# A change to a kernel

A Trainium2 kernel in raw Bass. Each change is traced through the code before it is run; then its result is given, and at the end why.

## The inputs

From the reference program:

~~~python
D_MODEL = 1024
BATCH = 1
SEQ = 256
DEPTH = 1
CHUNK = 64
N_HEADS_A = 16
HEAD_A = D_MODEL // N_HEADS_A
WIDTH_A = N_HEADS_A * HEAD_A
D_DECAY_LORA = 64
D_AAA_LORA = 64
D_GATE_LORA = 160
GN_EPS = 64e-5
SPLITS_A = (WIDTH_A, WIDTH_A, WIDTH_A, D_DECAY_LORA, D_AAA_LORA, D_GATE_LORA)
COLS_A = sum(SPLITS_A)
GMLP_CHUNK = 2 * CHUNK
N_GROUPS_B = 8
GROUP_B = 128
WIDTH_B = N_GROUPS_B * GROUP_B
LN_EPS = 1e-5
N_BRANCHES = 2
IN_COLS = COLS_A + 2 * WIDTH_B + N_BRANCHES * D_MODEL
N_EXPERTS = 32
TOP_K = 4
D_FF_EXPERT = D_MODEL
SWIGLU_LIMIT = 7.0
SWIGLU_ALPHA = 1.702
MOE_BLOCK = 128
RMS_EPS = 1e-5
kernel_name = "hybrid_rwkv7_gmlp_gated_moe_block"
_drawn_inputs = setup_inputs
def setup_inputs(seed: int = 0) -> dict:
    key = jax.random.key(seed)
    ks = jax.random.split(key, 32)
    L, D = DEPTH, D_MODEL
    f32 = jnp.float32
    def nrm(k, shape, scale):
        return jax.random.normal(k, shape, f32) * scale
    return {
        "x": jax.random.normal(ks[0], (BATCH, SEQ, D), f32),
        "norm1_g": 1.0 + nrm(ks[1], (L, D), 0.05),
        "w_in": nrm(ks[2], (L, D, IN_COLS), D ** -0.5),
        "b_gate": nrm(ks[3], (L, N_BRANCHES * D), 0.1),
        "time_mix": jax.random.uniform(ks[4], (L, COLS_A), f32),
        "w_decay_up": nrm(ks[5], (L, D_DECAY_LORA, WIDTH_A), D_DECAY_LORA ** -0.5),
        "w0": jax.random.uniform(ks[6], (L, WIDTH_A), f32, minval=-5.0, maxval=-1.0),
        "a_up": nrm(ks[7], (L, D_AAA_LORA, WIDTH_A), D_AAA_LORA ** -0.5),
        "a0": nrm(ks[8], (L, WIDTH_A), 0.1),
        "g_up": nrm(ks[9], (L, D_GATE_LORA, WIDTH_A), D_GATE_LORA ** -0.5),
        "k_k": 0.85 + nrm(ks[10], (L, WIDTH_A), 0.05),
        "k_a": 1.0 + nrm(ks[11], (L, WIDTH_A), 0.05),
        "r_k": nrm(ks[12], (L, WIDTH_A), 0.1),
        "gn_w": 1.0 + nrm(ks[13], (L, WIDTH_A), 0.05),
        "gn_b": nrm(ks[14], (L, WIDTH_A), 0.02),
        "ln_v_g": 1.0 + nrm(ks[15], (L, WIDTH_B), 0.05),
        "ln_v_b": nrm(ks[16], (L, WIDTH_B), 0.02),
        "w_spatial": nrm(ks[17], (L, N_GROUPS_B, GMLP_CHUNK, GMLP_CHUNK), GMLP_CHUNK ** -0.5),
        "b_spatial": 1.0 + nrm(ks[18], (L, N_GROUPS_B, GMLP_CHUNK), 0.1),
        "w_out": nrm(ks[19], (L, D, D), D ** -0.5),
        "norm2_g": 1.0 + nrm(ks[20], (L, D), 0.05),
        "w_router": nrm(ks[21], (L, D, N_EXPERTS), D ** -0.5),
        "b_router": nrm(ks[22], (L, N_EXPERTS), 0.01),
        "w_gate_up": nrm(ks[23], (L, N_EXPERTS, D, 2 * D_FF_EXPERT), D ** -0.5),
        "b_gate_up": nrm(ks[24], (L, N_EXPERTS, 2 * D_FF_EXPERT), 0.02),
        "w_down": nrm(ks[25], (L, N_EXPERTS, D_FF_EXPERT, D), D_FF_EXPERT ** -0.5),
        "b_down": nrm(ks[26], (L, N_EXPERTS, D), 0.02),
        "norm_f_g": 1.0 + nrm(ks[27], (D,), 0.05),
    }
def setup_inputs(seed=0):
    import zlib
    import numpy as np
    out = dict(_drawn_inputs(seed))
    spreads = {}
    factors = {'a0': 2.706, 'gn_b': 3.046, 'ln_v_b': 4.28, 'b_gate_up': 5.598, 'b_down': 6.461}
    for name, (base, spread) in spreads.items():
        noise = np.random.default_rng([zlib.crc32(name.encode()), seed]).standard_normal(out[name].shape)
        drawn = base * np.exp(spread * noise) if base else spread * noise
        out[name] = __import__('jax').numpy.asarray(drawn.astype(out[name].dtype))
    for name, factor in factors.items():
        out[name] = (out[name] * factor).astype(out[name].dtype)
    return out
~~~

## The kernel

This version passes the check below. Parts that the changes do not touch are left out, as marked.

~~~python
import numpy as np
import concourse.bass as bass
from concourse import mybir
from contextlib import ExitStack
T, D = 256, 1024
P = 128
KT = D // P
TB = T // P
HEADS, HD = 16, 64
CH = 64
NCH = T // CH
PAIRS = HEADS * NCH
# ... lines 13 to 17 left out
EXPERTS, TOPK = 32, 4
FF = D
SLOTS = 64
# ... lines 21 to 23 left out
VEC, VROWS = {}, 0
# ... lines 25 to 56 left out
def build(nc, cst, x, norm1_g, w_in, b_gate, time_mix, w_decay_up, w0, a_up, a0, g_up, k_k, k_a, r_k,
# ... lines 58 to 61 left out
    V, S, G, E = nc.vector, nc.scalar, nc.gpsimd, nc.tensor
    MUL, ADD, SUB = ALU.mult, ALU.add, ALU.subtract
    ctx = ExitStack()
    with ctx:
        KB = 1024
# ... lines 67 to 84 left out
        xacc = keep.take("xacc", TB * D)
        small = keep.take("small", 512)
# ... lines 87 to 101 left out
        FRONT = QREG + 2304
# ... lines 103 to 147 left out
        HALF = D // 2
# ... lines 149 to 156 left out
        ysl = at("ysl", FRONT + 28 * KB, HALF)
# ... lines 158 to 167 left out
        gc = m4.take("gc", HALF)
        acts = gc
        oht = [m4.take("oht0", T), at("oht1", FRONT + 23 * KB, T)]
        nf = at("nf", FRONT + 41 * KB, D)
        m4 = Map(QREG + 24 * KB, FRONT + 23 * KB)
        lg, el, mask, posm, gate = (m4.take(n, TB * EXPERTS) for n in ("lg", "el", "mask", "posm", "gate"))
        m4 = Map(FRONT + 61 * KB, END)
        uc, sgm = (m4.take(n, HALF) for n in ("uc", "sgm"))
        og = [m4.take(f"og{b}", TB * P) for b in range(2)]
        aT = m4.take("aT", HALF)
        npass = m4.take("npass", 8, i32)
        def C(name, rows=slice(0, P)):
            a, n = CST[name]
            return cs_[rows, a:a + n]
        def vcol(name, i=0):
            return vec[:, VEC[name][0] + i:VEC[name][0] + i + 1]
        scr_a = nc.dram_tensor("scr_a", [P, 32, 32], fp32).ap()
        scr_x = nc.dram_tensor("scr_x", [P, 32, 32], fp32).ap()
        ps = ctx.enter_context(nc.psum_tensor("ps", [P, 8 * 512], fp32))
        def bank(b, lo=0, n=512, parts=slice(0, P)):
            return ps[parts, 512 * b + lo:512 * b + lo + n]
        def sem(name):
            return ctx.enter_context(nc.semaphore(name))
        misc = [sem(f"misc_loaded{i}") for i in range(2)]
# ... lines 192 to 206 stand in the diff
            def __init__(self, eng):
                self.eng, self.n = eng, {}
            def __call__(self, name):
                self.n[name] = self.n.get(name, 0) + 1
                self.eng.wait_ge(sm[name], self.n[name])
        class Chain:
            def __init__(self, eng, s):
                self.eng, self.s, self.n = eng, s, 0
            def __call__(self, ins):
# ... lines 216 to 227 left out
        f_loads = [c0 + 2 * P * i for c0 in (U0, G0 + D, G0) for i in range(4)]
# ... lines 229 to 268 left out
        PIECES = EXPERTS * 6 + 1
        FILLS = [len(range(slot, PIECES, RING)) for slot in range(RING)]
        def gu_piece(e, i):
            return i if e == 0 else 6 * e - 2 + i
        def dn_pieces(e):
            first = 6 * e + 8 if e < EXPERTS - 1 else PIECES - 3
            if e < EXPERTS - 1:
                return [(first, 0, range(4)), (first + 1, 1, range(4))]
            return [(first, 0, range(4)), (first + 1, 1, range(2)), (first + 2, 1, range(2, 4))]
# ... lines 278 to 281 left out
        def more_passes(eng, one_pass):
            with eng.register("more_passes") as count:
                def read_count():
                    eng.wait_ge(sm["npass_ready"], 1)
                    eng.reg_load(count, npass[0:1, 0:1])
                one_pass(0, read_count)
                with eng.If_ne(count, 1):
                    last = eng.value_load(npass[0:1, 0:1], min_val=1, max_val=T // SLOTS)
                    with eng.Fori(1, last) as p:
                        one_pass(p)
# ... lines 292 to 297 stand in the diff
        @block.sync
        def _(sp):
            w_in_v = w_in[0].rearrange("(k p) n -> p k n", p=P)
            sp.dma_start(xacc[:, 0:D], x[0, 0:P, :]).then_inc(x_in, 16)
            sp.dma_start(xacc[:, D:2 * D], x[0, P:T, :]).then_inc(x_in, 16)
            sp.dma_start(cs_[:, :], cst).then_inc(misc[0], 16)
            sp.wait_ge(sm["zeroed"], 1)
            for name, src in (("w0", w0[0]), ("a0", a0[0]), ("k_k", k_k[0]), ("k_a", k_a[0]), ("r_k", r_k[0])):
                r = VEC[name][0]
                sp.dma_start(vrow[r:r + KT, :], src.rearrange("(r p) -> r p", p=P)).then_inc(sm["rows_in"], 16)
            for n, (c0, w) in enumerate(a_cols):
                if n >= 8:
                    sp.wait_ge(sm["proj_done"], n - 7)
                sp.dma_start(unit(n % 8).rearrange("p (k n) -> p k n", k=KT)[:, :, 0:w], w_in_v[:, :, c0:c0 + w]).then_inc(unit_sem("a", n), 16)
            for n in range(2):
                sp.wait_ge(sm["proj_done"], NA - 3 if n == 0 else NA)
                sp.dma_start(unit(4 - 4 * n, 4).rearrange("p (k n) -> p k n", k=KT), w_in_v[:, :, V0 + 512 * n:V0 + 512 * (n + 1)]).then_inc(unit_sem("v", n), 16)
            for j, c0 in enumerate(f_loads):
                if j < 4:
                    sp.wait_ge(sm["pv_done"], 2 * (j // 2) + 2)
                else:
                    sp.wait_ge(sm["f_done"], 2 * (j - 4) + 2)
                sp.dma_start(unit((2 * j + 4) % 8, 2).rearrange("p (k n) -> p k n", k=KT), w_in_v[:, :, c0:c0 + 2 * P]).then_inc(unit_sem("f", j), 16)
            for k in range(KT):
                sp.wait_ge(sm["f_done"], 2 * (8 + k // 2) + 2)
                sp.dma_start(unit((k + 4) % 8), w_out[0, k * P:(k + 1) * P, :]).then_inc(unit_sem("o", k), 16)
# ... lines 324 to 330 left out
            assert len(pieces) == PIECES
            def load(n):
                lo = 2 * D * (n == PIECES - 1)
                sp.dma_start(ring[slot_of(n)][:, lo:lo + pieces[n].shape[-1]], pieces[n]).then_inc(ring_full[slot_of(n)], 16)
            for n in range(3):
                sp.wait_ge(sm["y_done"], n + 2)
# ... lines 337 to 339 left out
            sp.wait_ge(sm["m_ready"], KT * NCH)
            load(5)
            load(6)
            sp.wait_ge(sm["out_done"], 2 * TB)
            for n in range(7, RING):
                load(n)
            def weights(p, read_count=None):
                for n in range(RING if read_count is not None else 0, PIECES):
                    if read_count is not None and n == PIECES // 2:
                        read_count()
                    before = n - RING if n >= RING else n + RING * (FILLS[n] - 1) - PIECES
# ... lines 351 to 362 stand in the diff
            pool.wait_ge(sm["zeroed"], 1)
            def rows(name, src):
                r = VEC[name][0]
                pool.dma_start(vrow[r:r + KT, :], src.rearrange("(r p) -> r p", p=P)).then_inc(misc[1], 16)
            rows("norm1", norm1_g[0])
            rows("norm2", norm2_g[0])
            pool.dma_start(n2row[:, :], norm2_g[0].rearrange("(r p) -> r p", p=2 * P)).then_inc(misc[1], 16)
            rows("mix_k", time_mix[0, D:2 * D])
# ... lines 371 to 373 left out
            pool.dma_start(upw[0:LORA, :], w_decay_up[0]).then_inc(sm["upw_in"], 16)
            pool.dma_start(upw[LORA:P, :], a_up[0]).then_inc(sm["upw_in"], 16)
            pool.wait_ge(sm["up_done"], KT)
            pool.dma_start(bsp[:, :], b_spatial[0].rearrange("g i -> (g i)").partition_broadcast(P)).then_inc(sm["aff_in"], 16)
            pool.wait_ge(sm["feat_ready"], KT)
            pool.dma_start(wsr[:, :].rearrange("i (g j) -> i g j", g=GROUPS),
                           w_spatial[0].rearrange("g i j -> i g j")).then_inc(sm["ws_in"], 16)
            pool.dma_start(lng[:, :], ln_v_g[0].partition_broadcast(P)).then_inc(sm["aff_in"], 16)
            pool.dma_start(lnb[:, :], ln_v_b[0].partition_broadcast(P)).then_inc(sm["aff_in"], 16)
            pool.wait_ge(sm["x_st"], 16)
            pool.dma_start(gu1[:, :], g_up[0, 0:P, :]).then_inc(sm["gu_in"], 16)
            pool.dma_start(gu2[:, :], g_up[0, P:GLORA, :]).then_inc(sm["gu_in"], 16)
            pool.wait_ge(sm["sp_out"], GROUPS)
            pool.wait_ge(sm["x21_out"], 2)
            pool.dma_start(wr[:, :].rearrange("p (k n) -> p k n", k=KT),
                           w_router[0].rearrange("(k p) n -> p k n", p=P)).then_inc(sm["late_in"], 16)
            pool.dma_start(br[:, :], b_router[0].partition_broadcast(P)).then_inc(sm["late_in"], 16)
            pool.dma_start(bd, b_down[0]).then_inc(sm["b_in"], 16)
            for q in range(2):
                for h_ in range(2):
                    pool.dma_start(bgu[32 * q:32 * q + 32, HALF * h_:HALF * (h_ + 1)],
                                   b_gate_up[0, :, D * h_ + HALF * q:D * h_ + HALF * (q + 1)]).then_inc(sm["b_in"], 16)
            pool.dma_start(nf[:, :], norm_f_g.partition_broadcast(P)).then_inc(sm["nf_in"], 16)
        @block.scalar
        def _(act):
            act_ = S.activation
            own = Own(act)
            act.wait_ge(sm["zeroed"], 1)
            for name, src in (("mix_r", time_mix[0, 0:D]), ("mix_v", time_mix[0, 2 * D:3 * D]), ("b_ga", b_gate[0, 0:D]),
                              ("b_gb", b_gate[0, D:2 * D]), ("gn_w", gn_w[0]), ("gn_b", gn_b[0])):
                r = VEC[name][0]
                act.dma_start(vrow[r:r + KT, :], src.rearrange("(r p) -> r p", p=P)).then_inc(sm["rows_in"], 16)
            act.wait_ge(sm["eps_ready"], 1)
# ... lines 407 to 531 left out
            for q in range(NCH):
                act.wait_ge(sm["r_done"], q + 1)
                act_(rb[:, :], bank(4), ACT.Copy).then_inc(sm["r_out"], 1)
# ... lines 535 to 538 left out
                act.wait_ge(sm["y_done"], q + 1)
                act_(ysq[:, :], bank(7), ACT.Square).then_inc(sm["ysq_out"], 1)
                if q < NCH - 1:
                    act_(yn[q][:, :], bank(7), ACT.Copy).then_inc(sm["y_out"], 1)
                for kind, c in filler(q, 2, "ab"):
                    gate_sigmoid(tile_no(kind, c))
                act.wait_ge(sm["var_done"], q + 1)
                act_(small[:, 264 + 8 * q:272 + 8 * q], bank(3, 0, KT), ACT.Sqrt, scale=1.0 / HD, bias=small[:, 62:63]).then_inc(sm["gn_root"], 1)
            def x2_square(tb, half):
                act.wait_ge(sm["o_out"], 2 * tb + half + 1)
                act_(aT[:, :], xacc[:, tb * D + HALF * half:tb * D + HALF * (half + 1)], ACT.Square,
                     accum_out=small[:, 20 + 2 * tb + half:21 + 2 * tb + half]).then_inc(sm["sumsq"], 1)
                own("sumsq")
            def x2_root(tb):
                act.wait_ge(sm["ss_ready"], tb + 1)
                act_(small[:, 28 + tb:29 + tb], small[:, 21 + 2 * tb:22 + 2 * tb], ACT.Sqrt, scale=1.0 / D, bias=small[:, 26 + tb:27 + tb]).then_inc(sm["xrms"], 1)
                own("xrms")
            def exponent(tb):
                act.wait_ge(sm["neg_max"], tb + 1)
                e_ = slice(tb * EXPERTS, (tb + 1) * EXPERTS)
                act_(el[:, e_], lg[:, e_], ACT.Exp, bias=small[:, 30 + tb:31 + tb]).then_inc(sm["e_out"], 1)
                own("e_out")
# ... lines 561 to 564 left out
            act.wait_ge(sm["x2_ps"], 2)
            act_(mT_v[:, :, 0:P], ps[:, 4 * 512:6 * 512].rearrange("p (k t) -> p k t", k=KT), ACT.Copy).then_inc(sm["mT_ready"], 1)
            own("mT_ready")
            x2_square(1, 0)
            act.wait_ge(sm["x2_ps"], 3)
            act_(mT_v[:, 0:4, P:T], bank(4).rearrange("p (k t) -> p k t", k=4), ACT.Copy).then_inc(sm["mT_ready"], 1)
            own("mT_ready")
            x2_square(1, 1)
            x2_root(1)
            exponent(0)
# ... lines 575 to 594 stand in the diff
                    if e < EXPERTS:
                        act.wait_ge(sm["gc_ready"], after(p, e + 1))
                        act_(sgm[:, :], gc[:, :], ACT.Sigmoid, scale=ALPHA).then_inc(sm["sig_done"], 1)
                    if e == EXPERTS and read_count is not None:
                        read_count()
            more_passes(act, moe)
            act_(small[:, 63:64], small[:, 60:61], ACT.Sqrt).then_inc(sm["xrms"], 1)
            own("xrms")
            done = act.value_load(npass[0:1, 0:1], min_val=1, max_val=T // SLOTS)
# ... lines 604 to 613 stand in the diff
            link(V.memset(small[:, 60:61], RMS_EPS))
            link(V.memset(small[:, 61:62], LN_EPS))
            V.memset(small[:, 62:63], GN_EPS).then_inc(sm["eps_ready"], 1)
            own("eps_ready")
            for b in range(2):
                V.memset(dec[b][:, 0:NCH * (CH + 1):CH + 1], 1.0).then_inc(sm["ones_set"], 1)
            dve.wait_ge(sm["xrms"], 2)
            link(V.reciprocal(small[:, 4:6], small[:, 2:4]))
            for tb in range(TB):
                V.tensor_scalar(xn[:, tb * D:(tb + 1) * D], xacc[:, tb * D:(tb + 1) * D], small[:, 4 + tb:5 + tb], None, MUL).then_inc(sm["xn_ready"], 1)
            dve.wait_ge(sm["vec_ps"], 1)
            V.tensor_copy(vec[:, 0:VROWS], bank(4, 0, VROWS)).then_inc(sm["vec_ready"], 1)
            V.tensor_copy(vec[:, VROWS:VROWS + KT].rearrange("p (i r) -> p r i", r=2), bank(4, P, KT).rearrange("p (r i) -> p r i", r=2)).then_inc(sm["vec_ready"], 1)
            dve.wait_ge(sm["vec_ready"], 2)
            for tb in range(TB):
                dve.wait_ge(sm["h_ps"], tb + 1)
                V.tensor_tensor(hT[:, :].rearrange("p (k t) -> p k t", k=KT)[:, :, tb * P:(tb + 1) * P],
                                ps[:, tb * 1024:(tb + 1) * 1024].rearrange("p (k t) -> p k t", k=KT),
                                vec[:, 0:KT].unsqueeze(2).to_broadcast([P, KT, P]), MUL).then_inc(sm["h_ready"], 1)
            first = VEC["mix_r"][0]
            V.tensor_scalar(dvec[:, 0:MIXES], vec[:, first:first + MIXES], -1.0, 1.0, MUL, ADD).then_inc(sm["dvec_ready"], 1)
            first = VEC["k_a"][0]
            V.tensor_scalar(dvec[:, MIXES:MIXES + KT], vec[:, first:first + KT], -1.0, 1.0, MUL, ADD).then_inc(sm["dvec_ready"], 1)
            def mix(n, dst, col, rows=P):
                dve.wait_ge(sm["z_copied"], n + 1)
                r = slice(0, rows)
                V.scalar_tensor_tensor(dst[r, 1:T], proj_slot(n)[r, 0:T - 1], col[r, :], dst[r, 1:T], MUL, ADD).then_inc(sm["mixed"], 1)
# ... lines 641 to 644 left out
            dve.wait_ge(sm["nrm_root"], 1)
            link(V.tensor_scalar(small[:, 200:232], small[:, 200:232], 1e-12, None, ALU.max))
            link(V.reciprocal(small[:, 232:264], small[:, 200:232]))
            def diagonal(c):
                if c >= 2:
                    dve.wait_ge(sm["rn_done"], c - 1)
                V.tensor_tensor(by_q(dn[c % 2][:, :]), C("half_ident").unsqueeze(1).to_broadcast([P, NCH, CH]),
                                small[:, 232 + NCH * c:232 + NCH * (c + 1)].unsqueeze(2).to_broadcast([P, NCH, CH]), MUL).then_inc(sm["dn_ready"], 1)
            def gram_evac(c):
                dve.wait_ge(sm["gram_done"], c + 1)
                for b_, dst in ((4, GB_v), (5, GK_v)):
                    V.tensor_tensor(dst[:, c, :, :], bank(b_).rearrange("p (q t) -> p q t", q=NCH),
                                    C("gmask").unsqueeze(1).to_broadcast([P, NCH, P]), MUL).then_inc(sm["gram_out"], 1)
# ... lines 658 to 671 left out
                V.tensor_tensor(kp[:, :], zk[:, cols], kaff[b][:, :], MUL).then_inc(sm["kp_ready"], 1)
# ... lines 673 to 690 left out
                V.tensor_tensor(bf[b][:, 0:T], b0[:, :], inv[b][:, :], MUL).then_inc(sm["feat_ready"], 1)
# ... lines 692 to 718 left out
                    V.tensor_scalar(small[:, 324:326], small[:, 324:326], -1.0 / D, None, MUL).then_inc(sm["ln_mean"], 2)
# ... lines 720 to 723 left out
                V.tensor_tensor(v_, v_, lnb[:, :], ADD).then_inc(sm["vn_ready"], 1)
# ... lines 725 to 731 left out
                V.tensor_tensor(mb_v[:, g, :], mb_v[:, g, :], t1[:, 256 * (g % 2):256 * (g % 2) + T], MUL).then_inc(sm["sp_out"], 1)
            def gate_b(c):
                dve.wait_ge(sm["f_out"], tile_no("b", c) + 1)
                if ("s", c) in worked:
                    dve.wait_ge(sm["sp_out"], c + 1)
                V.tensor_tensor(mb_v[:, c, :], mb_v[:, c, :], sgb[c % 2][:, :], MUL).then_inc(sm["gb_used"], 1)
            def gate_a(c):
                dve.wait_ge(sm["f_out"], tile_no("a", c) + 1)
# ... lines 740 to 744 left out
                V.tensor_tensor(XM_v[:, c, :], XM_v[:, c, :], mb_v[:, c, :], ADD).then_inc(sm["gate_made"], 1)
# ... lines 746 to 761 left out
            V.tensor_copy(xw[96:128, :], ps[96:128, 4 * 512:6 * 512]).then_inc(sm["w1_out"], 1)
# ... lines 763 to 765 left out
            V.tensor_copy(GBs[64:96, :, 32:64], ps[64:96, 6 * 512:8 * 512].rearrange("p (s n) -> p s n", s=SYS)).then_inc(sm["x21_out"], 1)
# ... lines 767 to 777 left out
                    V.tensor_tensor(by_c(new[:, :]), by_c(bank(6)), pl, MUL).then_inc(sm["s_out"], 1)
                else:
                    link(V.tensor_tensor(new[:, :], bank(6), old[:, :], ADD))
                    V.tensor_tensor(by_c(new[:, :]), by_c(new[:, :]), pl, MUL).then_inc(sm["s_out"], 1)
# ... lines 782 to 789 left out
                V.tensor_tensor(yn[q][:, :], yn[q][:, :], bank(3), MUL).then_inc(sm["yn_ready"], 1)
# ... lines 791 to 796 left out
                V.tensor_tensor(x_, x_, y_, ADD).then_inc(sm["m_ready"], cs.stop - cs.start)
# ... lines 798 to 804 left out
                V.tensor_copy(ub[:, :], bank(5)).then_inc(sm["u_out"], 1)
# ... lines 806 to 828 left out
            V.tensor_tensor(XM_v[:, :, token_cols(last)], XM_v[:, :, token_cols(last)], by_c(t1[:, :]), ADD).then_inc(sm["m_ready"], KT)
# ... lines 830 to 832 left out
                V.tensor_tensor(o, o, bank(2 * tb + half), ADD).then_inc(sm["o_out"], 1)
# ... lines 834 to 836 left out
                V.tensor_scalar(small[:, 26 + tb:27 + tb], small[:, 20 + 2 * tb:21 + 2 * tb], 1.0 / D, RMS_EPS, MUL, ADD).then_inc(sm["ss_ready"], 1)
# ... lines 838 to 847 left out
                V.tensor_scalar(small[:, 30 + tb:31 + tb], m8[:, 0:1], -1.0, None, MUL).then_inc(sm["neg_max"], 1)
# ... lines 849 to 852 left out
                V.tensor_reduce(mask[:, e_], pk, AX.X, ADD).then_inc(sm["mask_ready"], 1)
# ... lines 854 to 864 left out
                V.tensor_scalar(gate[:, e_], el[:, e_], small[:, 34 + tb:35 + tb], None, MUL).then_inc(sm["gate_ready"], 1)
            def slots_of(pair, tb):
                for i in range(2):
                    e = 2 * pair + i
                    col = tb * EXPERTS + e
                    c0 = tb * 2 * SLOTS + i * SLOTS
# ... lines 871 to 878 left out
                V.tensor_copy(npass[:, 0:1], small[:, 41:42]).then_inc(sm["npass_ready"], 1)
# ... lines 880 to 893 left out
            V.tensor_copy(mT_v[:, 4:8, P:T], bank(5).rearrange("p (k t) -> p k t", k=4)).then_inc(sm["mT_rest"], 1)
# ... lines 895 to 911 left out
            def moe(p, read_count=None):
                if read_count is None:
                    dve.wait_ge(sm["ga_done"], after(p, 0))
                    dve.wait_ge(sm["oht_done"], after(p, 0))
                    V.tensor_scalar(posm[:, :], posm[:, :], float(-SLOTS), None, ADD).then_inc(sm["pos_moved"], 1)
                    dve.wait_ge(sm["pos_moved"], p)
# ... lines 918 to 921 left out
                if read_count is not None:
                    gates(0)
                    gates(1)
                    dve.wait_ge(sm["gate_ready"], 2)
                for e in range(EXPERTS):
                    pair = e // 2 + 1
                    if e >= 2:
                        dve.wait_ge(sm["oht_done"], after(p, e - 1))
                    weighted_slots(e)
                    if pair < EXPERTS // 2:
                        if e % 2 == 0:
                            if pair >= 2:
                                dve.wait_ge(sm["ga_done"], p * EXPERTS + 2 * pair - 2)
                            for tb in range(TB):
                                slots_of(pair, tb)
                        else:
                            gathered(p, pair, 0, MISC_BANK)
                            gathered(p, pair, 1, MISC_BANK)
                    if e == 2 and read_count is not None:
                        dve.wait_ge(sm["pos_done"], 3)
                        passes()
                    n = gu_piece(e, 3)
                    dve.wait_ge(sm["pieces_read"], p * PIECES + n + 1)
                    pairs = ps[:, GU_BANK * 512:(GU_BANK + 2) * 512].rearrange("p (f two) -> p two f", two=2)
                    V.tensor_scalar(gc[:, :], pairs[:, 0, :], LIMIT, None, ALU.min).then_inc(sm["gc_ready"], 1)
                    V.tensor_scalar(uc[:, :], pairs[:, 1, :], LIMIT, -LIMIT, ALU.min, ALU.max).then_inc(sm["gu_read"], 1)
                    dve.wait_ge(sm["gu_read"], after(p, e + 1))
                    V.scalar_tensor_tensor(uc[:, :], uc[:, :], 1.0, gc[:, :], ADD, MUL).then_inc(sm["ug_ready"], 1)
                    dve.wait_ge(sm["ug_ready"], after(p, e + 1))
                    dve.wait_ge(sm["sig_done"], after(p, e + 1))
                    by_row = lambda t: t[:, :].rearrange("q (p r) -> q p r", r=4)
                    V.tensor_tensor(acts[:, :].rearrange("q (r p) -> q p r", r=4), by_row(uc), by_row(sgm), MUL).then_inc(sm["act_ready"], 1)
                if read_count is not None:
# ... lines 955 to 966 stand in the diff
            ident = C("ident")
            hv = hT[:, :].rearrange("p (k t) -> p k t", k=KT)
            pe.wait_ge(misc[0], 16)
            for tb in range(TB):
                pe.wait_ge(sm["xn_ready"], tb + 1)
                for k in range(KT):
                    last = tr(ps[:, tb * 1024 + k * P:tb * 1024 + (k + 1) * P], xn[:, tb * D + k * P:tb * D + (k + 1) * P], ident)
                last.then_inc(sm["h_ps"], 1)
            pe.wait_ge(misc[1], 16 * 6)
            pe.wait_ge(sm["rows_in"], 16 * 11)
            tr(bank(4, 0, VROWS), vrow[0:VROWS, :], ident[0:VROWS, 0:VROWS])
            tr(bank(4, P, 4), n2row[:, 0:2 * P - 1:2], ident[0:4, 0:4])
            tr(bank(4, P + 4, 4), n2row[:, 1:2 * P:2], ident[0:4, 0:4]).then_inc(sm["vec_ps"], 1)
            pe.wait_ge(sm["h_ready"], 2)
            def project(n):
# ... lines 982 to 984 left out
                if earlier:
                    pe.wait_ge(sm["mixed"], earlier[-1] + 1)
# ... lines 987 to 989 left out
                last.then_inc(sm["proj_done"], 1)
            def lora_up(c):
                if c == 0:
                    pe.wait_ge(sm["lo_act"], 1)
                    pe.wait_ge(sm["upw_in"], 32)
                if c >= 2:
                    pe.wait_ge(sm["up_sig"], 2 * (c - 1))
                for b_, rows in ((2, slice(0, LORA)), (3, slice(LORA, P))):
                    last = mm(bank(b_ + 2 * (c % 2), 0, T), upw[rows, c * P:(c + 1) * P], zl[0][rows, :], start=True, stop=True)
                last.then_inc(sm["up_done"], 1)
            def key_norms(c):
                pe.wait_ge(sm["sq_ready"], c + 1)
# ... lines 1002 to 1004 left out
                last.then_inc(sm["nrm_done"], 1)
            def spread_norms(c):
                pe.wait_ge(sm["dn_ready"], c + 1)
                if c == 0:
                    pe.wait_ge(sm["up_sig"], 2 * KT)
# ... lines 1010 to 1300 left out
            def residual(tb):
                pe.wait_ge(sm["o_out"], 2 * tb + 2)
                for half in range(2):
                    mm(bank(OUT_BANK + 2 * tb + half), ident, xacc[:, tb * D + HALF * half:tb * D + HALF * (half + 1)], start=False, stop=False, skip_group_check=True)
# ... lines 1305 to 1310 left out
            def gate_rows():
                pe.wait_ge(sm["gate_ready"], 2)
                for tb in range(TB):
                    mm(bank(MISC_BANK, tb * P, P, slice(64, 96)), gate[:, tb * EXPERTS:(tb + 1) * EXPERTS], ident, start=True, stop=True).then_inc(sm["gt_ps"], 1)
            def down_bias():
                pe.wait_ge(sm["gt_ready"], 1)
                for tb in range(TB):
                    for half in range(2):
                        mm(bank(OUT_BANK + 2 * tb + half), gt[64:96, tb * P:(tb + 1) * P], bd[:, HALF * half:HALF * (half + 1)], start=False, stop=False, skip_group_check=True)
            m0, m1_ = mask[:, 0:EXPERTS], mask[:, EXPERTS:2 * EXPERTS]
            turn_x2(1, 0)
            pe.wait_ge(sm["mask_ready"], 1)
            mm(bank(6, 64, EXPERTS), C("before"), m0, start=True, stop=True)
            mm(bank(6, 96, EXPERTS), C("ones"), m0, start=True, stop=False, skip_group_check=True).then_inc(sm["pos_done"], 1)
            turn_x2(1, 1)
            logits(1)
            def last_positions():
                pe.wait_ge(sm["mask_ready"], 2)
                mm(bank(6, 96, EXPERTS), C("before"), m1_, start=False, stop=True, skip_group_check=True).then_inc(sm["pos_done"], 1)
            def gather(pair, k, b, tbs):
                for tb in tbs:
                    lo = tb * D + 2 * P * (k // 2) + k % 2
                    last = mm(bank(b, (k % 4) * 2 * SLOTS, 2 * SLOTS), xacc[:, lo:lo + 2 * P - 1:2], oh[pair % 2][:, tb * 2 * SLOTS:(tb + 1) * 2 * SLOTS],
                              start=tb == 0 and k % 4 == 0, stop=tb == TB - 1, skip_group_check=True)
                if k % 4 == 3 and TB - 1 in tbs:
                    last.then_inc(sm["ga_done"], 1)
            def gate_up(p, e, k):
                n, r0 = gu_piece(e, k // 2), 2 * D * (k % 2)
                w = ring[slot_of(n)]
                if k % 2 == 0:
                    pe.wait_ge(ring_full[slot_of(n)], 16 * fill_of(p, n))
                x_ = xT[e // 2 % 2][:, (2 * k + e % 2) * SLOTS:(2 * k + e % 2 + 1) * SLOTS]
                for q in range(2):
                    for half in range(2):
                        last = mm(bank(GU_BANK + q, 0, 512, slice(64 * half, 64 * half + 64)), x_, w[:, r0 + D * half + 512 * q:r0 + D * half + 512 * (q + 1)],
                                  start=k == 0, stop=k == KT - 1, skip_group_check=True)
                if k % 2:
                    last.then_inc(sm["pieces_read"], 1)
            def bias(e):
                for half in range(2):
                    for q in range(2):
# ... lines 1352 to 1366 stand in the diff
                pe.wait_ge(sm["og_ready"], after(p, e + 1))
                if e:
                    pe.wait_ge(sm["oht_out"], after(p, e))
                for tb in range(TB):
                    last = tr(bank(MISC_BANK, tb * P, P), og[e % 2][:, tb * P:(tb + 1) * P], ident)
# ... lines 1372 to 1390 stand in the diff
                first_pass = read_count is not None
                xt_of = lambda pair, half: p * EXPERTS + 2 * pair + half + 1
                if not first_pass:
                    pe.wait_ge(sm["ysl_out"], after(p, 0))
                    pe.wait_ge(sm["oht_out"], after(p, 0))
                for tb in range(TB):
                    if first_pass and tb:
                        last_positions()
# ... lines 1399 to 1459 stand in the diff
    import concourse.bacc as _bacc
    from concourse.bass_utils import run_bass_kernel_spmd as _run
    nc = _bacc.Bacc("TRN2", target_bir_lowering=False, num_devices=1)
    arrays, args = {"cst": constants()}, {}
    for name, a in inputs.items():
        arrays[name] = _np.ascontiguousarray(a)
    for name, a in arrays.items():
        args[name] = nc.dram_tensor(name, a.shape, mybir.dt.from_np(a.dtype), kind="ExternalInput").ap()
# ... lines 1468 to 1471 left out
~~~

## The check

Each version is built for the chip and then run in the instruction-level simulator with its race detector on. The run must end, and the outputs must be finite and agree with the reference within bounds. A version can fail by a data race, a semaphore race, a deadlock, NaN or inf, wrong values, a read of memory that it has not written, or a refusal by the build. The simulator fills memory that was never written with NaN and refuses most reads of bytes that still belong to an earlier tile.

## Change 1, to the kernel above

~~~diff
--- before.py
+++ after.py
@@ -192,15 +192,15 @@
         x_in = sem("x_in")
         wa_full = [sem(f"wa_full{i}") for i in range(8)]
         names = ("act_ready aff_in at_done at_out b0_ready b_in bk_out bonus_done bv_ready csum_ready d_ready dec_ready dn_ready "
-                 "dvec_ready e_out eps_ready f_done f_out feat_ready fin_ready ga_done ga_ready gate_made gate_ready gb_used "
-                 "gc_ready gl_done gn_root gram_done gram_out gt_ps gt_ready gu_in gu_read h_ps h_ready kaff_ready kp_ready "
-                 "kr_ready lanes_done lanes_ld lanes_st late_in lg_done ln_mean ln_root ln_var lo_act mT_ready mT_rest m_ready "
-                 "mask_ready mixed neg_max nf_in npass_ready nrm_done nrm_root o_out og_ready oh_ready oht_done oht_out ones_set "
-                 "out_done pieces_read plast_out pos_done pos_moved proj_done pv_done q_ready r_done r_out rb_done rk_done "
-                 "rn_done rows_in s_done s_out sc_done sig_done sk_done sp_done sp_out sq_ready ss_ready stored sumsq tr_done "
-                 "u_done u_out ug_ready up_done up_sig upw_in v_out var_done vc_done vc_out vec_ps vec_ready vn_ready w1_done "
-                 "w1_out wr_ready ws_in wst_ps wst_ready x1_ready x21_done x21_out x2_ps x_st xn_ready xrms xt_in xt_out y_done "
-                 "y_out yk_done yn_ready ysl_out ysq_out z_copied zeroed ").split()
+                 "dvec_ready e_out eps_ready f_done f_out feat_ready fin_last fin_ready ga_done ga_ready gate_made gate_ready "
+                 "gb_used gc_ready gl_done gn_root gram_done gram_out gt_ps gt_ready gu_in gu_read h_ps h_ready inv_ready "
+                 "kaff_ready kp_ready kr_ready lanes_done lanes_ld lanes_st last_stored late_in lg_done ln_mean ln_root ln_var "
+                 "lo_act mT_ready mT_rest m_ready mask_ready mixed neg_max nf_in npass_ready nrm_done nrm_root o_out og_ready "
+                 "oh_ready oht_done oht_out ones_set out_done pieces_read plast_out pos_done pos_moved proj_done pv_done q_ready "
+                 "r_done r_out rb_done rk_done rn_done rows_in s_done s_out sc_done sig_done sk_done sp_done sp_out sq_ready "
+                 "ss_ready stored sums_full sumsq tr_done u_done u_out ug_ready up_done up_sig upw_in v_out var_done vc_done "
+                 "vc_out vec_ps vec_ready vn_ready w1_done w1_out wr_ready ws_in wst_ps wst_ready wt_ready x1_ready x21_done "
+                 "x21_out x2_ps x_st xn_ready xrms xt_in xt_out y_done y_out yk_done yn_ready ysl_out ysq_out z_copied zeroed ").split()
         sm = {n: sem(n) for n in names}
         ring_full = [sem(f"ring_full{i}") for i in range(RING)]
         class Own:
@@ -292,6 +292,11 @@
         def after(p, e):
             return p * EXPERTS + e
         OUT_BANK, GU_BANK, DN_BANK, MISC_BANK = 0, 4, 6, 7
+        LAST = EXPERTS - 1
+        def at_place(e):
+            return (GU_BANK, uc) if e == LAST else (DN_BANK, aT)
+        def dn_place(e):
+            return (GU_BANK + 1, sgm) if e == LAST else (DN_BANK, ysl)
         WHOLE = 16
         def first_banks(p):
             return (OUT_BANK + 2, OUT_BANK + 3) if isinstance(p, int) else (MISC_BANK, DN_BANK)
@@ -351,12 +356,11 @@
                     sp.wait_ge(sm["pieces_read"], p * PIECES + before + 1)
                     load(n)
             more_passes(sp, weights)
-            for tb in range(TB):
-                for half in range(2):
-                    sp.wait_ge(sm["fin_ready"], 2 * tb + half + 1)
-                    c0 = HALF * half
-                    sp.dma_start(out[0, tb * P:(tb + 1) * P, c0:c0 + HALF], xacc[:, tb * D + c0:tb * D + c0 + HALF]).then_inc(sm["stored"], 16)
-            sp.wait_ge(sm["stored"], 64)
+            sp.wait_ge(sm["fin_ready"], 2)
+            sp.dma_start(out[0, 0:P, :], xacc[:, 0:D]).then_inc(sm["stored"], 16)
+            sp.wait_ge(sm["fin_ready"], 3)
+            sp.dma_start(out[0, P:T, 0:HALF], xacc[:, D:D + HALF]).then_inc(sm["stored"], 16)
+            sp.wait_ge(sm["stored"], 48)
         @block.gpsimd
         def _(pool):
             nc.gpsimd.memset(vrow[0:VROWS, :], 0.0).then_inc(sm["zeroed"], 1)
@@ -575,20 +579,25 @@
             exponent(1)
             def last_slots_out(p):
                 act.wait_ge(sm["pieces_read"], p * PIECES + PIECES)
+                b, slots = dn_place(LAST)
+                act_(slots[:, :], bank(b), ACT.Copy).then_inc(sm["ysl_out"], 1)
+            def slots_out(p, e):
+                act.wait_ge(sm["pieces_read"], p * PIECES + dn_pieces(e)[-1][0] + 1)
                 act_(ysl[:, :], bank(DN_BANK), ACT.Copy).then_inc(sm["ysl_out"], 1)
             def moe(p, read_count=None):
                 if read_count is None:
                     last_slots_out(p - 1)
                 for e in range(EXPERTS + 1):
-                    if e >= 2:
-                        n = dn_pieces(e - 2)[-1][0]
-                        act.wait_ge(sm["pieces_read"], p * PIECES + n + 1)
-                        act_(ysl[:, :], bank(DN_BANK), ACT.Copy).then_inc(sm["ysl_out"], 1)
+                    if 2 <= e < EXPERTS:
+                        slots_out(p, e - 2)
                     if e >= 1:
                         act.wait_ge(sm["oht_done"], after(p, e))
                         act_(oht[(e - 1) % 2][:, :], bank(MISC_BANK, 0, T), ACT.Copy).then_inc(sm["oht_out"], 1)
                         act.wait_ge(sm["at_done"], after(p, e))
-                        act_(aT[:, :], bank(DN_BANK), ACT.Copy).then_inc(sm["at_out"], 1)
+                        b, turned = at_place(e - 1)
+                        act_(turned[:, :], bank(b), ACT.Copy).then_inc(sm["at_out"], 1)
+                    if e == EXPERTS:
+                        slots_out(p, e - 2)
                     if e == WHOLE and read_count is not None:
                         act.wait_ge(sm["gt_ps"], TB)
                         act_(gt[64:96, :], bank(MISC_BANK, 0, T, slice(64, 96)), ACT.Copy).then_inc(sm["gt_ready"], 1)
@@ -604,10 +613,16 @@
             last_slots_out(done - 1)
             for tb in range(TB):
                 act.wait_ge(sm["sc_done"], done * TB + tb)
+                act.sem_inc(sm["sums_full"], 1)
                 act_(mT[:, 0:D], ps[:, 2 * tb * 512:(2 * tb + 2) * 512], ACT.Square, accum_out=small[:, 20 + tb:21 + tb]).then_inc(sm["sumsq"], 1)
                 own("sumsq")
                 act_(small[:, 22 + tb:23 + tb], small[:, 20 + tb:21 + tb], ACT.Sqrt, scale=1.0 / D, bias=small[:, 60:61]).then_inc(sm["xrms"], 1)
                 own("xrms")
+            act.wait_ge(sm["inv_ready"], 2)
+            act_(xacc[:, D + HALF:2 * D], xacc[:, D + HALF:2 * D], ACT.Identity, scale=small[:, 25:26]).then_inc(sm["fin_last"], 1)
+            act.wait_ge(sm["fin_last"], 1)
+            act.dma_start(out[0, P:T, HALF:D], xacc[:, D + HALF:2 * D]).then_inc(sm["last_stored"], 16)
+            act.wait_ge(sm["last_stored"], 16)
         @block.vector
         def _(dve):
             link, own = Chain(dve, dve_chain), Own(dve)
@@ -955,12 +970,29 @@
                     read_count()
             more_passes(dve, moe)
             dve.wait_ge(sm["nf_in"], 16)
-            for tb in range(TB):
+            def final_cols(tb, half):
+                return slice(tb * D + HALF * half, tb * D + HALF * (half + 1))
+            def weighted(tb, half):
+                dve.wait_ge(sm["sums_full"], tb + 1)
+                V.tensor_tensor(xacc[:, final_cols(tb, half)], bank(2 * tb + half), nf[:, HALF * half:HALF * (half + 1)], MUL).then_inc(sm["wt_ready"], 1)
+            def inverse(tb):
                 dve.wait_ge(sm["xrms"], 6 + tb)
-                link(V.reciprocal(small[:, 24 + tb:25 + tb], small[:, 22 + tb:23 + tb]))
-                for half in range(2):
-                    c_ = slice(tb * D + HALF * half, tb * D + HALF * (half + 1))
-                    V.scalar_tensor_tensor(xacc[:, c_], bank(2 * tb + half), small[:, 24 + tb:25 + tb], nf[:, HALF * half:HALF * (half + 1)], MUL, MUL).then_inc(sm["fin_ready"], 1)
+                V.reciprocal(small[:, 24 + tb:25 + tb], small[:, 22 + tb:23 + tb]).then_inc(sm["inv_ready"], 1)
+                dve.wait_ge(sm["inv_ready"], tb + 1)
+            def scaled(tb, half):
+                dve.wait_ge(sm["wt_ready"], 2 * tb + half + 1)
+                o = xacc[:, final_cols(tb, half)]
+                V.tensor_scalar(o, o, small[:, 24 + tb:25 + tb], None, MUL).then_inc(sm["fin_ready"], 1)
+            weighted(0, 0)
+            weighted(0, 1)
+            weighted(1, 0)
+            inverse(0)
+            scaled(0, 0)
+            scaled(0, 1)
+            weighted(1, 1)
+            dve.wait_ge(sm["wt_ready"], 4)
+            inverse(1)
+            scaled(1, 0)
         @block.tensor
         def _(pe):
             mm, tr = E.matmul, E.transpose
@@ -1352,15 +1384,16 @@
                         r = slice(32 * q, 32 * q + 32)
                         mm(bank(GU_BANK + q, 0, 512, slice(64 * half, 64 * half + 64)), ident[r, 32 * q + e:32 * q + e + 1].to_broadcast([32, SLOTS]),
                            bgu[r, HALF * half:HALF * (half + 1)], start=False, stop=False, skip_group_check=True)
-            def down(p, e):
+            def down(p, e, parts=None):
                 pe.wait_ge(sm["at_out"], after(p, e + 1))
-                for n, j, rs in dn_pieces(e):
+                turned, b = at_place(e)[1], dn_place(e)[0]
+                for n, j, rs in dn_pieces(e) if parts is None else parts:
                     w = ring[slot_of(n)]
                     pe.wait_ge(ring_full[slot_of(n)], 16 * fill_of(p, n))
                     for r in rs:
                         c0 = r * P + j * SLOTS
                         for half in range(2):
-                            last = mm(bank(DN_BANK, 0, 512, slice(64 * half, 64 * half + 64)), aT[:, c0:c0 + SLOTS],
+                            last = mm(bank(b, 0, 512, slice(64 * half, 64 * half + 64)), turned[:, c0:c0 + SLOTS],
                                       w[:, D * r + 512 * half:D * r + 512 * (half + 1)], start=j == 0 and r == 0, stop=j == 1 and r == 3)
                     last.then_inc(sm["pieces_read"], 1)
             def token_rows(p, e):
@@ -1372,19 +1405,21 @@
                 last.then_inc(sm["oht_done"], 1)
             def turn_acts(p, e):
                 pe.wait_ge(sm["act_ready"], after(p, e + 1))
-                if e:
+                if 0 < e < LAST:
                     pe.wait_ge(sm["ysl_out"], after(p, e))
+                b = at_place(e)[0]
                 for j in range(4):
-                    last = tr(bank(DN_BANK, j * P, P), acts[:, j * P:(j + 1) * P], ident)
+                    last = tr(bank(b, j * P, P), acts[:, j * P:(j + 1) * P], ident)
                 last.then_inc(sm["at_done"], 1)
-            def scatter(p, e):
+            def scatter(p, e, tbs=range(TB)):
                 pe.wait_ge(sm["ysl_out"], after(p, e + 1))
                 pe.wait_ge(sm["oht_out"], after(p, e + 1))
-                for tb in range(TB):
+                slots = dn_place(e)[1]
+                for tb in tbs:
                     for half in range(2):
                         r = slice(64 * half, 64 * half + 64)
-                        last = mm(bank(OUT_BANK + 2 * tb + half), oht[e % 2][r, tb * P:(tb + 1) * P], ysl[r, :], start=e == 0 and isinstance(p, int), stop=False, skip_group_check=True)
-                    if e == EXPERTS - 1:
+                        last = mm(bank(OUT_BANK + 2 * tb + half), oht[e % 2][r, tb * P:(tb + 1) * P], slots[r, :], start=e == 0 and isinstance(p, int), stop=False, skip_group_check=True)
+                    if e == LAST:
                         last.then_inc(sm["sc_done"], 1)
             pe.sem_inc(sm["sc_done"], 1)
             def moe(p, read_count=None):
@@ -1399,61 +1434,64 @@
                     pe.wait_ge(sm["oh_ready"], p * EXPERTS + tb + 1)
                     for k in range(KT):
                         gather(0, k, first_banks(p)[k // 4], [tb])
-                for e in range(EXPERTS + 1):
+                for e in range(EXPERTS):
                     pair = e // 2 + 1
-                    if e < EXPERTS:
-                        if e or not first_pass:
-                            pe.wait_ge(sm["gu_read"], after(p, e))
-                        for k in range(KT):
-                            if e % 2 == 0 and k % 4 == 0:
-                                pe.wait_ge(sm["xt_out"], xt_of(e // 2, k // 4))
-                            gate_up(p, e, k)
-                            gathering = e % 2 and pair < EXPERTS // 2
-                            if gathering and k == 0:
-                                pe.wait_ge(sm["oh_ready"], xt_of(pair, 1))
-                                if e > 1:
-                                    pe.wait_ge(sm["oht_out"], after(p, e - 1))
-                                for k_ in range(4):
-                                    gather(pair, k_, MISC_BANK, range(TB))
-                            if k == 2:
-                                if first_pass and e == 0:
-                                    pe.wait_ge(sm["b_in"], 16 * 5)
-                                bias(e)
-                                if e:
-                                    if e % 2 == 0:
-                                        pe.wait_ge(sm["xt_out"], xt_of(e // 2, 1))
-                                    elif gathering:
-                                        pe.wait_ge(sm["xt_out"], xt_of(pair, 0))
-                                    token_rows(p, e - 1)
-                                    turn_acts(p, e - 1)
-                                if e >= 2:
-                                    scatter(p, e - 2)
-                            if gathering and k == 5:
-                                pe.wait_ge(sm["oht_out"], after(p, e))
-                                for k_ in range(4, KT):
-                                    gather(pair, k_, MISC_BANK, range(TB))
-                            if first_pass and e == 2 and k == 0:
-                                pe.wait_ge(sm["xt_out"], xt_of(1, 1))
-                                mm(bank(MISC_BANK, 0, EXPERTS), C("ones"), m0, start=True, stop=False)
-                                mm(bank(MISC_BANK, 0, EXPERTS), C("ones"), m1_, start=False, stop=True).then_inc(sm["pos_done"], 1)
-                            if first_pass and e == 2 and k == 1:
-                                pe.wait_ge(sm["npass_ready"], 1)
-                            if first_pass and e == WHOLE and k == 4:
-                                pe.wait_ge(sm["oht_out"], after(p, e))
-                                gate_rows()
-                                residual(0)
-                                residual(1)
-                            if first_pass and e == WHOLE and k == 6:
-                                down_bias()
-                    else:
-                        token_rows(p, e - 1)
-                        turn_acts(p, e - 1)
-                        scatter(p, e - 2)
-                        if first_pass:
-                            read_count()
-                    if e:
+                    if e or not first_pass:
+                        pe.wait_ge(sm["gu_read"], after(p, e))
+                    for k in range(KT):
+                        if e % 2 == 0 and k % 4 == 0:
+                            pe.wait_ge(sm["xt_out"], xt_of(e // 2, k // 4))
+                        gate_up(p, e, k)
+                        gathering = e % 2 and pair < EXPERTS // 2
+                        if gathering and k == 0:
+                            pe.wait_ge(sm["oh_ready"], xt_of(pair, 1))
+                            if e > 1:
+                                pe.wait_ge(sm["oht_out"], after(p, e - 1))
+                            for k_ in range(4):
+                                gather(pair, k_, MISC_BANK, range(TB))
+                        if k == 2:
+                            if first_pass and e == 0:
+                                pe.wait_ge(sm["b_in"], 16 * 5)
+                            bias(e)
+                            if e:
+                                if e % 2 == 0:
+                                    pe.wait_ge(sm["xt_out"], xt_of(e // 2, 1))
+                                elif gathering:
+                                    pe.wait_ge(sm["xt_out"], xt_of(pair, 0))
+                                token_rows(p, e - 1)
+                                turn_acts(p, e - 1)
+                            if e >= 2:
+                                scatter(p, e - 2)
+                        if gathering and k == 5:
+                            pe.wait_ge(sm["oht_out"], after(p, e))
+                            for k_ in range(4, KT):
+                                gather(pair, k_, MISC_BANK, range(TB))
+                        if first_pass and e == 2 and k == 0:
+                            pe.wait_ge(sm["xt_out"], xt_of(1, 1))
+                            mm(bank(MISC_BANK, 0, EXPERTS), C("ones"), m0, start=True, stop=False)
+                            mm(bank(MISC_BANK, 0, EXPERTS), C("ones"), m1_, start=False, stop=True).then_inc(sm["pos_done"], 1)
+                        if first_pass and e == 2 and k == 1:
+                            pe.wait_ge(sm["npass_ready"], 1)
+                        if first_pass and e == WHOLE and k == 4:
+                            pe.wait_ge(sm["oht_out"], after(p, e))
+                            gate_rows()
+                            residual(0)
+                            residual(1)
+                        if first_pass and e == WHOLE and k == 6:
+                            down_bias()
+                    if 0 < e < LAST:
                         down(p, e - 1)
-                scatter(p, EXPERTS - 1)
+                first, second = dn_pieces(LAST - 1)
+                down(p, LAST - 1, [first])
+                token_rows(p, LAST)
+                turn_acts(p, LAST)
+                down(p, LAST - 1, [second])
+                if first_pass:
+                    read_count()
+                scatter(p, LAST - 1, [0])
+                down(p, LAST)
+                scatter(p, LAST - 1, [1])
+                scatter(p, LAST)
             more_passes(pe, moe)
 def kernel(**inputs):
     import numpy as _np
~~~

### Trace

1. The diff in order.
 - Names: adds `fin_last`, `inv_ready`, `last_stored`, `sums_full`, `wt_ready`.
 - Places: `at_place`/`dn_place` send expert 31 to banks 4 and 5 and to tiles `uc` and `sgm`; other experts keep bank 6, `aT`, `ysl`.
 - SP tail: two stores, on `fin_ready` 2 and 3, then `stored` 48.
 - ACT loop: slot copy of expert 30 moves after the `at_out` copy of expert 31; `last_slots_out` reads bank 5 into `sgm`.
 - ACT tail: `sums_full` before each Square; scaling and store of the last quarter.
 - DVE tail: product with `nf` first, then the scale.
 - PE: `down` takes parts, `turn_acts` and `scatter` take places, and the end of `moe` is reordered.

2. Names. Every new name is in the list, so `sm[...]` resolves. The list grows by five.

3. Piece order on PE. `gu_piece(31, 0..3)` gives 184..187. `dn_pieces(30)` gives 188, 189 and `dn_pieces(31)` gives 190, 191, 192. For e = 1..30 the loop runs `down(p, e - 1)`, ending with expert 29 (182, 183); e = 31 skips it. The tail consumes 188, then 189, then 190..192. The first trip e = 0 has no `down`; a middle trip e = 16 consumes expert 15's pieces 98, 99. `pieces_read` still rises once per piece to 193, and SP's refill waits keep their meaning.

4. Does `turn_acts(p, 31)` overwrite live gate data in bank 4? It waits `act_ready` 32. DVE reads both gate banks for `gc` and `uc`, waits `gu_read`, then increments `act_ready` on the last product. Both banks are therefore read. It skips the `ysl_out` wait, which guarded only bank 6. Closed.

5. Tiles. ACT writes `uc` after `at_done` 32, which follows `act_ready` 32, the last DVE read of `uc`. `sgm` is last read by that same product, and is rewritten after all 193 pieces. `acts` is `gc`, read by the transposes and not rewritten before the next pass. Both new tiles have HALF = 512 columns, one bank; the last slice is c0 = 3*128+64 = 448, ending at 512.

6. Can the new tail deadlock? PE does 188, `token_rows(31)` (`og_ready` 32, `oht_out` 31), `turn_acts(31)`, then 189. ACT at e = 31 supplied `oht_out` 31 and `at_out` 31. At e = 32 ACT takes `oht_done` 32, `at_done` 32, gives `at_out` 32, then waits pieces_read 190, which PE meets with piece 189 without needing `at_out` 32. That copy gives `ysl_out` 31, so `scatter(30, [0])` proceeds. `down(31)` needs `at_out` 32, already issued. `last_slots_out` waits 193 and gives `ysl_out` 32 for `scatter(31)`. PE's moved `read_count` reads `npass`, ready since e = 2. No cycle.

7. Is `ysl` overwritten under `scatter(29)`? That scatter is issued in e = 31 at k == 2, before piece 189. The Trainium skill's TensorE page says matmuls start and complete in program order, so pieces_read 190 covers it. `oht[1]` for expert 31 is written after `oht_done` 32, also behind `scatter(29)`; `scatter(30)` uses `oht[0]`.

8. Accumulation groups. `down(30)` stays open in bank 6 while transposes go to banks 7 and 4; different banks leave its bits alone. `down(31)` starts bank 5 after gate_up stopped at k = 7. The split scatter visits each output bank once for expert 30, with start false.

9. Next pass. PE waits `ysl_out` 32(p) and `oht_out` 32(p). ACT's reads of banks 6, 7 and 5 are thereby over; its read of bank 4 ended with `at_out`, awaited by `down(31)`. DVE's next write of `uc` follows a next-pass piece, behind PE's reads. ACT's next `sgm` write follows `gc_ready` of that pass, likewise. For done = 1, 2 or 4 the counts scale by 32 and 193.

10. `sc_done`. The initial increment is 1; each pass adds two, only from `scatter(31)`. ACT waits 2*done, then 2*done+1: banks 0, 1 final, then banks 2, 3 final. `sums_full` is a sequencer increment behind that wait. It need not signal any ACT compute; it only passes on PE's completion.

11. Then DVE `weighted(0, 0)` reads bank 0 after `sums_full` 1, while ACT's Square reads `ps[:, 0:1024]`, banks 0 and 1. Nothing orders the two. The same holds for bank 2 with the second Square. Is that a race? Both only read PSUM; ACT writes `mT` and `small` 20/21, DVE writes `xacc`. No bytes change, so results do not depend on order. The PSUM page nevertheless warns that ScalarE-read with VectorE-read on one bank and quadrant collides on the chip. Whether the simulator's detector counts reads against reads is not settled by a printed line. This stays open as the main risk.

12. DVE tail in numbers. `wt_ready` is 1, 2, 3, then `inverse(0)` waits `xrms` 6 and `inv_ready` 1. `scaled(0, 0)` and `scaled(0, 1)` wait `wt_ready` 1 and 2. `weighted(1, 1)` makes 4, awaited before `inverse(1)`, which waits `xrms` 7. `scaled(1, 0)` waits 3. The waits cover same-engine read-after-write, which the VectorE page says program order does not. ACT gets to `xrms` 6 and 7 without needing DVE, so there is no cycle.

13. Does ACT's last quarter see its data? It waits `inv_ready` 2, issued after DVE had observed `wt_ready` 4, so `xacc[:, D + HALF:2 * D]` and `small[:, 25:26]` are complete. ACT updates in place; DVE and SP never touch that quarter afterward. `fin_last` 1 precedes the DMA, and `last_stored` 16 is awaited. Identity takes a [P, 1] scale, legal for ScalarE.

14. Stores. `fin_ready` 2 covers both halves of block 0 and 3 covers the first half of block 1; one engine increments in order. Three quarters go through two SP DMAs, which total 32, yet SP waits `stored` 48. Are there other increments of `stored`? The removed code waited 64 for four output DMAs, 16 each, so no other increments existed among those counted. The new SP increments are 16 for `out[0, 0:P, :]` and 16 for `out[0, P:T, 0:HALF]`: 32. ACT increments `last_stored`, not `stored`.

15. Could an earlier DMA add to `stored`? In the printed code none does, and the old count of 64 equals 4*16 exactly; an extra earlier 16 would have made the old final wait pass before all four stores landed. Left-out lines could contain one, but the printed ones show a maximum of 32. So `sp.wait_ge(sm["stored"], 48)` is never met, on any schedule.

16. Weighing. The reordered tail of the expert loop closes by counts. The overlapping PSUM reads are a possible conflict, and they come earlier in time, but two reads change no bytes. The wait for 48 with only 32 arriving is certain by the printed lines. SP is expected to stand at its final wait for ever.

Verdict before the run: it deadlocks (chance of passing: 15 in 100).

### Result

The version failed with a data race.

~~~text
PsumBankConflict: PSUM bank conflict (core 0): Activation READ(ps) and the earlier DVE READ(ps) both use PSUM bank 0, partitions 0-31, and nothing orders them: the earlier instruction is DVE instruction #642 and engine Activation is only synchronized with DVE instructions through #641.
Prior Instruction I-4471 : DVE TensorTensor wait:S[sums_full]>=1 out=[dt.float32@xacc_52_set:[[2048, 128], [1, 512]]] in=[dt.float32@ps_set:[[4096, 128], [1, 512]], dt.float32@nf_151_set:[[1024, 128], [1, 512]]] op=AluOpType.mult  update:S[wt_ready]++1
Current Instruction I-2566 : ACT Activation out=[dt.float32@mT_145_set:[[2048, 128], [1, 1024]], dt.float32@small_53_set+20:[[512, 128], [1, 1]]] in=[dt.float32@ps_set:[[4096, 128], [1, 1024]], 0, 1, 0] func=ActivationFunctionType.Square  update:S[sumsq]++1
~~~

## Trying a fix

Step 11: DVE #642 (I-4471) and Square I-2566 both read bank 0, since `sums_full` rises before Square; raise it after `own("sumsq")`, keeping product before scale. Steps 14 and 15: the `stored` wait becomes 32.

~~~diff
--- before.py
+++ after.py
@@ -361,5 +361,5 @@
             sp.wait_ge(sm["fin_ready"], 3)
             sp.dma_start(out[0, P:T, 0:HALF], xacc[:, D:D + HALF]).then_inc(sm["stored"], 16)
-            sp.wait_ge(sm["stored"], 48)
+            sp.wait_ge(sm["stored"], 32)
         @block.gpsimd
         def _(pool):
@@ -614,7 +614,7 @@
             for tb in range(TB):
                 act.wait_ge(sm["sc_done"], done * TB + tb)
-                act.sem_inc(sm["sums_full"], 1)
                 act_(mT[:, 0:D], ps[:, 2 * tb * 512:(2 * tb + 2) * 512], ACT.Square, accum_out=small[:, 20 + tb:21 + tb]).then_inc(sm["sumsq"], 1)
                 own("sumsq")
+                act.sem_inc(sm["sums_full"], 1)
                 act_(small[:, 22 + tb:23 + tb], small[:, 20 + tb:21 + tb], ACT.Sqrt, scale=1.0 / D, bias=small[:, 60:61]).then_inc(sm["xrms"], 1)
                 own("xrms")
~~~

Each `sums_full` increment now follows a completed Square, so DVE reads banks 0 and 1 only after the first Square and banks 2 and 3 only after the second. While the second Square runs, DVE stays in the other two banks. ACT needs no DVE result before either increment, so no cycle forms. The two SP stores supply exactly 32. The remaining risk is a second conflict at the end of the expert loop or a left-out use of `stored`; both look small. Chance of passing: 88 in 100.

The patched version passed the check.

The run confirms that the two edits together pass; the patched version was not run on a chip, and neither edit was tested alone. The new order cures the race. It gives up the overlap of each block's product with its own `Square`; block 0's products may still run beside the second `Square`. As `weighted(1, 0)` stands before `inverse(0)`, block 0's scaling now also waits for that `Square`; the reordering that would free it was not tried.

## Why change 1 failed

The deciding rule comes from the message and the Trainium skill's PSUM page: two engines on one bank and quadrant must be ordered, reads against reads included. Before the change, DVE's `dve.wait_ge(sm["xrms"], 6 + tb)` stood before its bank reads, and ACT raises `xrms` only after `own("sumsq")`, so the `Square` was over. The second fault has a plainer rule: a wait must not ask for more than its increments supply.

On a chip, an overlap of these reads would raise the collision error, by the same page's measurements of ScalarE-read with VectorE-read, mostly with wrong data.

The trace in hindsight. Step 11 found the pair and said "No bytes change, so results do not depend on order", then cited the page's warning without withdrawing that sentence. The same page contradicts it, since colliding readers mostly get wrong data. Step 16 repeated "two reads change no bytes". `sem_inc` before the `Square` and a DVE wait on `sums_full` alone were enough to forecast the race. Step 10 rightly said that the increment passes on PE's completion, but its "It need not signal any ACT compute" was false: DVE's read of the bank also had to be ordered against ACT's own read in the `Square`.

Step 16 also ranked by certainty a wait that comes after these reads. Steps 14 and 15 counted it rightly from the printed lines, but the race stopped the check first, so the hang was never run. The patched version passes with the wait at 32, which shows that 32 is reached; no run tried 48 with the race gone.

To carry over. When a change lets one engine reach a PSUM bank earlier, check that its accesses are ordered against those of every other engine on the same bank and quadrant, reads as well as writes, because two engines there at the same time collide even if both only read.
